# A change to a kernel

A Trainium2 kernel in raw Bass. Each change is traced through the code before it is run; then its result is given, and at the end why.

## The inputs

From the reference program:

~~~python
D_MODEL = 1024
BATCH = 1
SEQ = 256
DEPTH = 1
CHUNK = 64
EPS = 1e-6
ATTN_HEAD_DIM = 64
ATTN_WIDTH = D_MODEL // 2
ATTN_HEADS = ATTN_WIDTH // ATTN_HEAD_DIM
LEFT_CHUNKS = 8
BAND = (LEFT_CHUNKS + 1) * CHUNK
REL_CLIP = 128
N_REL = 2 * REL_CLIP + 1
DN_HEAD_DIM = 128
DN_WIDTH = D_MODEL - ATTN_WIDTH
DN_HEADS = DN_WIDTH // DN_HEAD_DIM
CONV_WIDTH = 4
MIX_WIDTH = ATTN_WIDTH + DN_WIDTH
IN_PROJ_WIDTH = 3 * ATTN_WIDTH + 4 * DN_WIDTH + 2 * DN_HEADS
PEER_HEADS = 8
PEER_KEY_DIM = 256
PEER_HALF = PEER_KEY_DIM // 2
N_KEYS = 128
N_EXPERTS = N_KEYS * N_KEYS
PEER_TOPK = 16
PEER_BLOCK = 128
HG_HEADS = 8
HG_DK = 128
HG_DV = 128
HG_KEY_WIDTH = HG_HEADS * HG_DK
HG_WIDTH = HG_HEADS * HG_DV
SB_HEADS = 16
SB_DH = 64
SB_WIDTH = SB_HEADS * SB_DH
SB_BLOCK = 128
FF_HIDDEN = (8 * D_MODEL + 3 * 256 - 1) // (3 * 256) * 256
IN_SPLITS = (HG_KEY_WIDTH, HG_KEY_WIDTH, HG_WIDTH, HG_WIDTH, SB_WIDTH, SB_WIDTH, SB_WIDTH, D_MODEL, D_MODEL)
IN_WIDTH = sum(IN_SPLITS)
def setup_inputs(seed=0):
    out = dict(first_inputs(seed))
    for name, value in second_inputs(seed + 1).items():
        if name != "x":
            out[name + "_2"] = value
    return out
def setup_inputs(seed=0):
    import zlib
    import numpy as np
    out = dict(_drawn_inputs(seed))
    spreads = {}
    factors = {'norm1_gain': 5.356,
     'attn_q_gain': 8.0,
     'attn_k_gain': 8.0,
     'attn_out_gain': 23.629,
     'dn_a_log': 3.118,
     'dn_out_gain': 7.685,
     'norm2_gain': 10.959,
     'peer_query_gain': 13.057,
     'norm1_gain_2': 3.928,
     'hg_out_norm_2': 107.8,
     'sb_q_norm_2': 40.235,
     'sb_k_norm_2': 36.854,
     'norm2_gain_2': 14.806}
    for name, (base, spread) in spreads.items():
        noise = np.random.default_rng([zlib.crc32(name.encode()), seed]).standard_normal(out[name].shape)
        drawn = base * np.exp(spread * noise) if base else spread * noise
        out[name] = jnp.asarray(drawn.astype(out[name].dtype))
    for name, factor in factors.items():
        out[name] = (out[name] * factor).astype(out[name].dtype)
    return out
~~~

## The kernel

This version passes the check below. Parts that the changes do not touch are left out, as marked.

~~~python
from contextlib import ExitStack
import concourse.bass as bass
from concourse import mybir
F32 = mybir.dt.float32
F32R = mybir.dt.float32r
U32 = mybir.dt.uint32
BF16 = mybir.dt.bfloat16
ALU = mybir.AluOpType
ACT = mybir.ActivationFunctionType
AX = mybir.AxisListType.X
P = 128
D = 1024
KT = D // P
S = 256
# ... lines 15 to 17 left out
SLOTS = 4
SLOT = 2048
# ... lines 20 to 22 left out
O_CONST = 0
# ... lines 24 to 28 left out
O_RING = O_W_LO + BUFFERS * UNIT
O_R = O_RING + SLOTS * SLOT
O_PICKS = O_R + P * S
O_ONE = O_PICKS + 3 * S + 640
O_ST = O_ONE + 2048
WORDS = O_ST + 1024
class Stream:
# ... lines 36 to 48 left out
    def words(self, n, first, count):
# ... lines 50 to 87 left out
class Pieces:
# ... lines 89 to 92 left out
    def __getitem__(self, key):
        _, k, tokens = key
        return self.piece(k)[:, k if k < 2 else (k + 2) % 4, tokens]
def build(nc, A, out):
    with ExitStack() as ctx:
        lead = ctx.enter_context(nc.sbuf_tensor("lead", [P, O_R], F32))
        mem = ctx.enter_context(nc.sbuf_tensor("mem", [P, WORDS - O_R], F32))
# ... lines 100 to 117 left out
        def at(off, *shape):
            n = 1
            for s in shape:
                n *= s
            v = lead[:, off:off + n] if off < O_R else mem[:, off - O_R:off - O_R + n]
            if len(shape) == 2:
                v = v.rearrange("p (a b) -> p a b", b=shape[1])
            elif len(shape) == 3:
                v = v.rearrange("p (a b c) -> p a b c", b=shape[1], c=shape[2])
            return v
        def wide(ap, n):
            return ap.unsqueeze(2).to_broadcast([ap.shape[0], ap.shape[1], n])
# ... lines 130 to 136 left out
        iota = at(O_CONST + 896, P)
# ... lines 138 to 145 left out
        def atr(off, *shape):
            n = shape[0] * (shape[1] if len(shape) > 1 else 1)
# ... lines 148 to 154 left out
            return v.rearrange("p (a b) -> p a b", b=shape[1]) if len(shape) == 2 else v
# ... lines 156 to 177 left out
        FF = A["w_ffn_out_2"].shape[1]
# ... lines 179 to 201 left out
        def split_hi(act, n, g, u, rounds):
# ... lines 203 to 205 left out
            act.copy(w_hi[g % BUFFERS], st.words(n, u * UNIT, UNIT)).then_inc(hi_ready, 1)
        def split_lo(dve, n, g, u, rounds):
            dve.wait_ge(hi_ready, rounds * (UPC * SLOTS) + (g + 1))
            dve.tensor_tensor(w_lo[g % BUFFERS], st.words(n, u * UNIT, UNIT), w_hi[g % BUFFERS].bitcast(F32),
                              ALU.subtract).then_inc(lo_ready, 1)
        def await_unit(pe, g, rounds):
            pe.wait_ge(lo_ready, rounds * (UPC * SLOTS) + (g + 1))
        def three(pe, o, lhs, rhs, start, stop, **kw):
            for i, (a, b) in enumerate(((0, 0), (0, 1), (1, 0))):
# ... lines 215 to 270 left out
        def transposes(pe, pairs):
            for o, i in pairs:
                last = pe.transpose(o, i, ident[0:i.shape[0], 0:i.shape[0]])
# ... lines 274 to 283 left out
        def turned_lo(dve, s_hi, s_lo, b0=0, o_hi=O_X_HI, o_lo=O_X_LO):
            for q in range(4):
                dve.wait_ge(s_hi, b0 + q + 1)
                hi, lo = (atr(o, KT * S)[:, q * 512:(q + 1) * 512] for o in (o_hi, o_lo))
                dve.tensor_tensor(lo, ps[:, b0 + q, :], hi.bitcast(F32), ALU.subtract).then_inc(s_lo, 1)
        x = at(O_R, TT, D)
        O_MODS = O_R + TT * D
# ... lines 291 to 293 left out
        c_wide = at(O_R + P * S + 776 + 3 * D, KT, P // 2)
# ... lines 295 to 309 left out
        O_FILL = O_R + P * S + 776
# ... lines 311 to 316 left out
        late_tiles = [at(O_R + (4 + i) * D, D) for i in range(KT)]
# ... lines 318 to 320 left out
        gate_turned = at(O_R + 4 * D, P)[0:KT]
# ... lines 322 to 354 left out
        def load_gate(eng, row):
            eng.wait_ge(s_grow, 16)
            eng.dma_start(row, gate_rows.to_broadcast([P, D])).then_inc(s_grow, 16)
# ... lines 358 to 366 left out
        class Norm:
# ... lines 368 to 389 left out
            def lo(self, dve, q):
                dve.wait_ge(self.s_hi, 2 * q + 2)
                ks = (2 * q, 2 * q + 1)
                if self.shift is None:
                    for k in ks:
                        dve.scalar_tensor_tensor(out=x_lo[:, k, :], in0=self.bank(k), scalar=self.scale[:, k:k + 1],
                                                 in1=x_hi[:, k, :].bitcast(F32), op0=ALU.mult,
                                                 op1=ALU.subtract).then_inc(self.s_lo, 1)
# ... lines 398 to 401 left out
                for k in ks:
                    dve.wait_ge(self.s_full, k + 1)
                    dve.tensor_tensor(x_lo[:, k, :], self.full[:, k, :], x_hi[:, k, :].bitcast(F32), ALU.subtract)\
# ... lines 405 to 407 left out
        class FirstNorm(Norm):
# ... lines 409 to 428 left out
            def low_part(self, dve, k):
                dve.wait_ge(self.s_hi, k + 1)
                dve.wait_ge(self.s_full, k + 1)
                dve.tensor_tensor(x_lo[:, k, :], self.full[:, k, :], x_hi[:, k, :].bitcast(F32), ALU.subtract)\
                    .then_inc(self.s_lo, 1)
        class Turn:
# ... lines 435 to 448 left out
            def lo(self, dve, q):
                dve.wait_ge(self.s_hi, q + 1)
                dve.tensor_tensor(self.pair(x_lo, q), ps[:, 4 + q, :], self.pair(x_hi, q).bitcast(F32), ALU.subtract)\
# ... lines 452 to 469 left out
        NREL = A["attn_rel_bias"].shape[2]
# ... lines 471 to 484 left out
        with nc.Block() as block:
            n0, g0 = n_in
            @block.sync
            def _(sp):
                sp.dma_start(c_row, A["c"].to_broadcast([P, D])).then_inc(s_c, 16)
# ... lines 490 to 492 left out
                for i, name in enumerate(("attn_q_gain", "attn_k_gain")):
                    for rows in (slice(0, DA), slice(DA, P)):
                        sp.dma_start(qk_gain[rows, i:i + 1], A[name].rearrange("l d -> d l")).then_inc(s_par, 16)
                sp.dma_start(att_gain, A["attn_out_gain"].to_broadcast([P, 512])).then_inc(s_par, 16)
# ... lines 497 to 502 left out
            def _(pool):
# ... lines 504 to 513 left out
                pool.iota(iota, pattern=[[1, P]], base=0, channel_multiplier=0,
# ... lines 515 to 585 left out
            def _(dve):
                def mods(k):
                    dve.wait_ge(landed[n_ada[k] % SLOTS], st.landed_value(n_ada[k]))
                    for i in range(2):
                        v = st.words(n_ada[k], i * D, D)
# ... lines 591 to 614 left out
                dve.tensor_tensor(ba_lo, w_ba, ba_hi.bitcast(F32), ALU.subtract)
# ... lines 616 to 628 left out
                def scaled(tt, first):
                    v = heads(tt, first)
                    dve.tensor_tensor(v, v, wide(tiny[:, 64 + 16 * tt + first:64 + 16 * tt + first + HA], DA), ALU.mult)
# ... lines 632 to 664 left out
            def _(act):
                act.dma_start(taps_rows, A["dn_conv_w"][0].rearrange("i (t c) -> (i t) c", c=P)).then_inc(s_taps, 16)
                act.dma_start(mod_bias, A["b_ada"]).then_inc(s_cols, 16)
                for i, name in enumerate(("norm1_gain", "norm2_gain", "norm1_gain_2", "norm2_gain_2")):
# ... lines 669 to 781 left out
        s_tr, s_ev_v, s_ev_a, s_sc, s_diff, s_exp, s_pt, s_ptv, s_o, s_on, s_osq, s_ostd, s_dv = (
# ... lines 783 to 786 left out
        s_gpre, s_ge, s_gl, s_g, s_gcm, s_ln, s_root = (sem("dn_" + n) for n in (
            "gate_sum", "gate_exp", "gate_ln", "gate", "cumulated", "norm_ln", "norm_roots"))
        with nc.Block() as block:
            @block.sync
            def _(sp):
                sp.dma_start(dn_par[:, 0:4], A["dn_a_log"].to_broadcast([P, 4])).then_inc(s_par_dn, 16)
                sp.dma_start(dn_par[:, 4:8], A["dn_dt_bias"].to_broadcast([P, 4])).then_inc(s_par_dn, 16)
                sp.dma_start(dn_gain, A["dn_out_gain"].to_broadcast([P, P])).then_inc(s_par_dn, 16)
# ... lines 795 to 803 left out
            def _(dve):
                step = Steps(dve, s_dv)
# ... lines 806 to 811 left out
                step(dve.tensor_tensor(by_tile(gc_), ab[:, :, 1, :], dn_par[:, 4:8].unsqueeze(1).to_broadcast([P, TT, HD]), ALU.add))
# ... lines 813 to 816 left out
                for half in range(2):
# ... lines 818 to 820 left out
                    for i, v in enumerate((ps[:, b0 + 2, :].rearrange("p (h t) -> p h t", t=P),
# ... lines 822 to 828 left out
                for b in range(6):
                    dve.wait_ge(s_pt, b + 1)
# ... lines 831 to 834 left out
                step(dve.scalar_tensor_tensor(out=by_tile(g_), in0=by_tile(tmp_), scalar=-1.0,
                                              in1=dn_par[:, 8:12].unsqueeze(1).to_broadcast([P, TT, HD]),
                                              op0=ALU.mult, op1=ALU.mult))
                step(dve.tensor_scalar(g_, g_, -110.0, None, ALU.max))
                dve.tensor_copy(g_wide, wide(g_, P)).then_inc(s_g, 1)
                dve.wait_ge(s_ge, 3)
# ... lines 841 to 845 left out
                for tt in range(TT):
                    dve.tensor_tensor(mix[:, tt, 0:512].rearrange("p (h d) -> p h d", d=DA),
                                      ps[:, 3 + tt, :].rearrange("p (h d) -> p h d", d=DA),
                                      wide(tiny[:, 112 + 8 * tt:120 + 8 * tt], DA), ALU.mult).then_inc(s_on, 1)
# ... lines 850 to 863 left out
            def _(act):
# ... lines 865 to 871 left out
                act.activation(tmp_, tmp_, ACT.Exp, scale=-1.0).then_inc(s_ge, 1)
                act.wait_ge(s_par_dn, 48)
                act.activation(dn_par[:, 8:12], dn_par[:, 0:4], ACT.Exp).then_inc(s_ge, 1)
                act.activation(by_tile(beta_), ab[:, :, 0, :], ACT.Exp, scale=-1.0).then_inc(s_ge, 1)
                for half in range(2):
                    act.wait_ge(s_diff, half + 1)
                    for hd in range(half * 4, half * 4 + 4):
                        b0, n = score_bank[half], hd % 4
                        for i, (a, b, v) in enumerate(((0, P, ps[:, b0 + 2, n * P:(n + 1) * P]),
# ... lines 881 to 888 left out
                act.wait_ge(s_ge, 1)
# ... lines 890 to 897 left out
                act.wait_ge(s_pt, 6)
# ... lines 899 to 904 left out
            def _(pe):
# ... lines 906 to 948 left out
                for b in range(6):
# ... lines 950 to 953 left out
                    transposes(pe, [(ps[:, prob_bank[b], j * P:(j + 1) * P],
                                     prob[:, (4 * b + j) // 3, (4 * b + j) % 3 * P:(4 * b + j) % 3 * P + P])
                                    for j in range(4)]).then_inc(s_pt, 1)
# ... lines 957 to 989 left out
        (s_zero, s_gbias, s_gexp, s_diff, s_dexp, s_beg, s_tk, s_kk, s_L, s_dv) = (sem("dn_" + n) for n in (
            "inverse_cleared", "gate_bias_loaded", "gate_exps", "differences", "decays", "beta_decay",
            "k_transposed", "grams", "lower", "steps"))
        with nc.Block() as block:
# ... lines 994 to 1027 left out
            def _(dve):
                step = Steps(dve, s_dv)
                step(dve.tensor_tensor(Dm, wide(gc_, P), gcB, ALU.subtract))
                dve.tensor_scalar(DT, Dm, -1.0, 0.0, ALU.mult, ALU.min).then_inc(s_diff, 1)
                dve.wait_ge(s_diff, 1)
                dve.tensor_tensor(egk_[:, 0:HD], gcB[:, 0:HD, P - 1], gc_[:, 0:HD], ALU.subtract)
# ... lines 1034 to 1037 left out
                step(dve.tensor_tensor(Dm, Dm, strict_low.unsqueeze(1).to_broadcast([P, U, P]), ALU.mult))
                step(dve.tensor_tensor(Dm, Dm, wide(beta_, P), ALU.mult))
# ... lines 1040 to 1045 left out
                dve.tensor_copy(T, unit_blocks.to_broadcast([P, U, HP]))
                dve.tensor_copy(TI, unit_blocks.to_broadcast([P, U, HP]))
# ... lines 1048 to 1070 left out
        (s_u, s_ue, s_uT, s_w, s_wT, s_st, s_ste, s_wS, s_vn, s_o, s_oe, s_std, s_dv) = (sem("delta_" + n) for n in (
            "u", "u0_copied", "u1_copied", "w", "w_copied", "state", "state_copied", "w_state", "v_new", "out",
            "out_sums", "out_std", "steps"))
        with nc.Block() as block:
# ... lines 1075 to 1078 left out
            def _(pool):
                for i in range(6):
# ... lines 1081 to 1084 left out
                    pool.tensor_tensor(Cm[i % 4], L, lev[:, i:i + 1, 0:HP].to_broadcast([P, U, HP]), ALU.mult)\
                        .then_inc(s_C, 1)
                for tt in range(TT):
                    z3 = zsil[:, tt, :].rearrange("p (h d) -> p h d", d=P)
                    one = pool.tensor_tensor(z3, z3, dn_gain.unsqueeze(1).to_broadcast([P, HD, P]), ALU.mult)
# ... lines 1090 to 1195 left out
            def _(dve):
                step = Steps(dve, s_dv)
                for i in range(6):
                    for a in range(2):
# ... lines 1200 to 1204 left out
                        dve.tensor_tensor(v, v, w, ALU.subtract)
                        v = half_columns(flat_half(TI, a), i, 1)
                        dve.tensor_tensor(v, v, half_columns(ps[:, 4 + a, 0:256], i, 1), ALU.subtract).then_inc(s_T, 1)
# ... lines 1208 to 1222 left out
                dve.tensor_tensor(vnew[:, HD:U, :], vnew[:, HD:U, :], ps[:, 4, :].rearrange("p (u t) -> p u t", t=P),
                                  ALU.subtract).then_inc(s_vn, 1)
# ... lines 1225 to 1323 left out
        acts = at(O_R, P, S)
        CLEAR = 83
        O_Q = O_R + CLEAR * S
# ... lines 1327 to 1343 left out
        assert O_M + 4608 <= O_R + P * S
        pickT = at(O_PICKS, 3, S)
        (s_ld, s_qa, s_qv, s_sq, s_std, s_qn, s_kt, s_kto, s_t, s_tv, s_ta, s_sc, s_scv, s_sca, s_dv) = (
# ... lines 1347 to 1350 left out
        with nc.Block() as block:
# ... lines 1352 to 1355 left out
            def _(sp):
                sp.dma_start(x_spill, at(O_R, TT * D)).then_inc(s_sp, 16)
                sp.dma_start(keys[:, 0, :], A["peer_sub_keys_1"][0]).then_inc(s_ld, 16)
                sp.dma_start(keys[:, 1, :], A["peer_sub_keys_2"][0]).then_inc(s_ld, 16)
                sp.dma_start(q_gain, A["peer_query_gain"].to_broadcast([P, KD])).then_inc(s_ld, 16)
# ... lines 1361 to 1388 left out
                        pe.wait_ge(s_ta, 4)
                    for j in range(4):
                        u = 4 * b + j
                        mm = pe.matmul(ps[:, b, j * P:(j + 1) * P], qT[:, u % 16, u // 16 * P:(u // 16 + 1) * P],
                                       keysT[:, u % 2, :], start=True, stop=True)
                    mm.then_inc(s_sc, 1)
            @block.vector
            def _(dve):
                step = Steps(dve, s_dv)
                def scale(c):
                    dve.wait_ge(s_std, c + 1)
                    inv = tiny[:, 64 + 4 * c:68 + 4 * c]
                    step(dve.reciprocal(inv, tiny[:, 32 + 4 * c:36 + 4 * c]))
                    for i in range(4):
                        tt, hd = i // 2, 2 * c + i % 2
                        v = qrows[:, tt, hd * KD:(hd + 1) * KD]
                        one = dve.scalar_tensor_tensor(out=v, in0=v, scalar=inv[:, i:i + 1], in1=q_gain,
                                                       op0=ALU.mult, op1=ALU.mult)
                    one.then_inc(s_qn, 1)
                def beside(c, u):
                    if c == 1 and u == 6:
                        dve.wait_ge(s_ld, 48)
                    if c and u == 7:
                        scale(c - 1)
                norm_los(dve, norm2, n_query)
                split_groups(dve, split_lo, 3, n_query, 4, lambda c: dve.tensor_copy(
                    qrows[:, 0, c * 512:(c + 1) * 512], ps[:, c % 2 * 4, :]).then_inc(s_qv, 1), beside, AHEAD)
                dve.wait_ge(s_kt, 1)
                dve.tensor_copy(keysT, ps[:, 6, 0:256].rearrange("p (a n) -> p a n", n=P)).then_inc(s_kto, 1)
                scale(3)
                for b in range(0, 8, 2):
                    dve.wait_ge(s_t, b + 1)
                    dve.tensor_copy(qT[:, 2 * b:2 * b + 2, :], ps[:, b, :].rearrange("p (a t) -> p a t", t=S)).then_inc(s_tv, 1)
                for b in range(0, 8, 2):
                    dve.wait_ge(s_sc, b + 1)
                    dve.tensor_copy(score[:, 4 * b:4 * b + 4, :], ps[:, b, :].rearrange("p (a t) -> p a t", t=P)).then_inc(s_scv, 1)
            @block.scalar
            def _(act):
                def roots(c):
                    act.wait_ge(s_qa, c + 1)
                    act.wait_ge(s_qv, c + 1)
                    for i in range(4):
                        tt, hd, n = i // 2, 2 * c + i % 2, 4 * c + i
                        act.activation(at(O_Q - 4096 + n * KD, KD), qrows[:, tt, hd * KD:(hd + 1) * KD], ACT.Square,
                                       accum_out=tiny[:, n:n + 1]).then_inc(s_sq, 1)
                    act.wait_ge(s_sq, 4 * c + 4)
                    act.activation(tiny[:, 32 + 4 * c:36 + 4 * c], tiny[:, 4 * c:4 * c + 4], ACT.Sqrt, bias=eps,
                                   scale=1.0 / KD).then_inc(s_std, 1)
                def beside(c, u):
                    if c and u == 6:
                        roots(c - 1)
                norm_his(act, norm2, n_query)
                split_groups(act, split_hi, 4, n_query, 4, lambda c: act.copy(
                    qrows[:, 1, c * 512:(c + 1) * 512], ps[:, c % 2 * 4 + 1, :]).then_inc(s_qa, 1), beside, AHEAD)
                roots(3)
                for b in range(1, 8, 2):
                    act.wait_ge(s_t, b + 1)
                    act.copy(qT[:, 2 * b:2 * b + 2, :], ps[:, b, :].rearrange("p (a t) -> p a t", t=S)).then_inc(s_ta, 1)
                for b in range(1, 8, 2):
                    act.wait_ge(s_sc, b + 1)
                    act.copy(score[:, 4 * b:4 * b + 4, :], ps[:, b, :].rearrange("p (a t) -> p a t", t=P)).then_inc(s_sca, 1)
        query_sems = retired()
        GT = 4
        NB4 = S // GT
        GATE0 = 20
        BT = 2 * GT
        NB8 = S // BT
# ... lines 1456 to 1472 stand in the diff
        n0, g0 = n_down
        DG = P // 4
        n1, g1 = n_up
        (s_xsum, s_xsq, s_ld, s_rd0, s_rd1, s_pr, s_ah, s_al, s_rows, s_udv) = (sem("up_" + n) for n in (
            "x_rows", "x_squares", "x_loaded", "acts_loaded0", "acts_loaded1", "weights", "weights_hi", "weights_lo",
            "rows_done", "steps"))
        s_rd = (s_rd0, s_rd1)
        s_late, s_gate, s_gt, s_gtc, s_grow = (sem(n) for n in (
            "late_tiles_loaded", "gate_column", "gate_turned", "gate_turned_out", "gate2_row"))
        x_back = at(O_R + TT * D, TT, D)
        got = [at(o, 1024) for o in (O_ONE, O_ST)]
        UG = P // 4
        expert_sems = retired()
        a_hi, a_lo = ([atr(first, 1024)] + [atr(rest + q % 2 * 1024, 1024) for q in range(1, UG)]
                      for first, rest in ((O_ONE + 1024, O_X_HI), (O_PICKS, O_X_LO)))
        with nc.Block() as block:
# ... lines 1489 to 1495 stand in the diff
            def _(sp):
                st.issue(sp, n_up[0] + 24)
                sp.wait_ge(s_pr, 12)
                for i in range(KT):
                    load_late(sp, i)
                    st.issue(sp, n_up[0] + 26 + 2 * i)
                st.issue(sp, n_in2a[0])
                sp.wait_ge(s_pr, 10)
                sp.dma_start(at(O_R + TT * D, TT * D), x_spill).then_inc(s_ld, 16)
                st.issue(sp, n_in2a[0] + SLOTS)
            @block.tensor
            def _(pe):
                def gates(n):
                    pe.wait_ge(s_o1, n + 1)
                    pe.wait_ge(s_o2, n + 1)
                    if n >= 2:
                        pe.wait_ge(s_ge, 2 * n - 2)
# ... lines 1513 to 1520 stand in the diff
                    if c >= 2:
                        pe.wait_ge(s_G, c - 1)
                    for k in range(KT):
                        u = KT * c + k
                        await_unit(pe, g0 + u, 0)
                        parts = [w[(g0 + u) % BUFFERS] for w in (w_hi, w_lo)]
                        for m in range(4):
                            ms = slice(m * P, (m + 1) * P)
                            for i, (a, b) in enumerate(((0, 0), (0, 1), (1, 0))):
                                mm = pe.matmul(ps[:, c % 2 * 2 + m // 2, m % 2 * S:(m % 2 + 1) * S], parts[a][:, ms],
                                               (x_hi, x_lo)[b][:, k, :], start=k == 0 and i == 0 and m % 2 == 0,
                                               stop=k == KT - 1 and i == 2, skip_group_check=True)
                        mm.then_inc(unit_used, 1)
                        if u == KT * GATE0 - 2:
                            pe.wait_ge(s_gn, 1)
                            transposes(pe, [(psf[:, 2048 + (i * TT + tt) * P:2048 + (i * TT + tt + 1) * P],
                                             pickT[:, i, tt * P:(tt + 1) * P])
                                            for i in range(3) for tt in range(TT)]).then_inc(s_t, 1)
                        if u in slot_of:
                            gates(slot_of[u])
                def half(i, tt):
                    tile, c = divmod(i, 2)
                    q = tile // 4
                    ts = slice(tile % 4 * S + tt * P, tile % 4 * S + (tt + 1) * P)
                    return three(pe, ps[:, 4 + 2 * tt + c, :], [v[q][:, ts] for v in (a_hi, a_lo)],
                                 [w[(g1 + i) % BUFFERS] for w in (w_hi, w_lo)], tile == 0, tile == P - 1)
                pe.wait_ge(s_ge, NB4)
                for i in range(2 * P - 4):
                    if i % 8 == 0:
                        pe.wait_ge(s_al, i // 8 + 1)
                    await_unit(pe, g1 + i, 0)
                    half(i, 0)
                    half(i, 1).then_inc(unit_used, 1)
                    if i == 8 * 29:
                        pe.wait_ge(s_gate, 1)
                        transposes(pe, [(ps[0:KT, 0, 0:P], mod_cols[:, 5 * KT:6 * KT])]).then_inc(s_gt, 1)
                for i in range(2 * P - 4, 2 * P):
                    await_unit(pe, g1 + i, 0)
                    mm = half(i, 0)
                mm.then_inc(s_rows, 1)
                for i in range(2 * P - 4, 2 * P):
                    half(i, 1).then_inc(unit_used, 1)
            @block.scalar
            def _(act):
                def gelu(c):
                    act.wait_ge(unit_used, used_value(g0 + KT * c + 7))
                    if c:
                        act.wait_ge(s_st, 16 * c)
                    act.activation(staged, psf[:, c % 2 * 1024:(c % 2 + 1) * 1024], ACT.Gelu).then_inc(s_G, 1)
                def store(c):
                    act.wait_ge(s_G, c + 1)
                    act.dma_start(act_spill[:, c * 1024:(c + 1) * 1024], staged).then_inc(s_st, 16)
                def load_acts(q):
                    if q >= 2:
                        act.wait_ge(s_al, q - 1)
                    act.dma_start(got[q % 2], act_spill[:, q * 1024:(q + 1) * 1024]).then_inc(s_rd[q % 2], 16)
                def weights_hi(q):
                    act.wait_ge(s_pr, q + 1)
                    if q >= 2:
                        act.wait_ge(unit_used, used_value(g1 + 8 * q - 9))
                    act.copy(a_hi[q], got[q % 2]).then_inc(s_ah, 1)
                def gate_out(b):
                    act.wait_ge(s_gm, b + 1)
                    act.copy(G[:, :, b * GT:(b + 1) * GT],
                             ps[:, 4 + b % 4, :].rearrange("p (t i) -> p i t", i=P)).then_inc(s_ge, 1)
                for u in range(KT * DG):
                    split_hi(act, n0 + u // UPC, g0 + u, u % UPC, 0)
                    if u % 8 == 3 and u > 8:
                        gelu(u // 8 - 1)
                    if u % 8 == 4 and u > 8:
                        store(u // 8 - 1)
                    if u == KT * GATE0 - 5:
                        act.wait_ge(s_route, 1)
                        act.activation(pickT[:, 2, :], pickT[:, 2, :], ACT.Exp).then_inc(s_e, 1)
                    if u - 5 in slot_of:
# ... lines 1596 to 1602 stand in the diff
                for i in range(3):
                    split_hi(act, n1, g1 + i, i, 0)
                gelu(DG - 1)
                store(DG - 1)
                for i in range(3, 2 * P):
                    split_hi(act, n1 + i // UPC, g1 + i, i % UPC, 0)
                    q = i // 8
                    if i == 3:
                        act.wait_ge(s_st, 16 * DG)
                        load_acts(1)
                    if i % 8 == (3 if q else 6) and q + 1 < UG:
                        weights_hi(q + 1)
                    if i % 8 == 7 and q + 2 < UG:
                        load_acts(q + 2)
                load_roots(act)
                norm_roots(act, h, x, s_xsq, s_xsum)
            @block.vector
            def _(dve):
                step = Steps(dve, s_dv)
                u32 = lambda ap: ap.bitcast(U32)
                def top16(values, top, where, rows):
                    for r in rows:
                        one = dve.max(top[:, r, 0:8], values[:, r, :])
                        yield
                    step(one)
                    for r in rows:
                        one = dve.max_index(u32(where[:, r, 0:8]), top[:, r, 0:8], values[:, r, :])
                        yield
                    step(one)
                    for r in rows:
                        one = dve.match_replace(values[:, r, :], top[:, r, 0:8], values[:, r, :], -3.0e38)
                        yield
                    step(one)
                    for r in rows:
                        one = dve.max(top[:, r, 8:16], values[:, r, :])
                        yield
                    step(one)
                    for r in rows:
                        one = dve.max_index(u32(where[:, r, 8:16]), top[:, r, 8:16], values[:, r, :])
                        yield
                    step(one)
                def routing():
                    yield from top16(score, best, best_at, range(TT * 2 * NH))
                    step(dve.tensor_copy(best_ix, u32(best_at)))
                    yield
                    for tt in range(TT):
                        for hd in range(NH):
                            a = best[:, tt * 16 + 2 * hd, :]
                            b = best[:, tt * 16 + 2 * hd + 1, :]
                            one = dve.tensor_tensor(cand[:, tt * NH + hd, :].rearrange("p (a b) -> p a b", b=TOP), wide(a, TOP),
                                                    b.unsqueeze(1).to_broadcast([P, TOP, TOP]), ALU.add)
                            yield
                    step(one)
                    yield from top16(cand, picked, picked_at, range(TT * NH))
                    for tt in range(TT):
                        at_ = u32(at(O_V + 1792 + tt * P, P))
                        step(dve.tensor_scalar(u32(part_u[:, 0, :]), at_, 4, None, ALU.logical_shift_right))
                        step(dve.tensor_scalar(u32(part_u[:, 1, :]), at_, 15, None, ALU.bitwise_and))
                        step(dve.tensor_copy(part_of, u32(part_u)))
                        yield
                        eq = at(O_M, P, TOP)
                        for half in range(2):
                            step(dve.tensor_tensor(eq, wide(part_of[:, half, :], TOP),
                                                   iota[:, 0:TOP].unsqueeze(1).to_broadcast([P, P, TOP]), ALU.is_equal))
                            for _ in range(5):
                                yield
                            for hd in range(NH):
                                e3 = eq[:, hd * TOP:(hd + 1) * TOP, :]
                                ix = best_ix[:, tt * 16 + 2 * hd + half, :]
                                one = dve.tensor_tensor(e3, e3, ix.unsqueeze(1).to_broadcast([P, TOP, TOP]), ALU.mult)
                                yield
                            step(one)
                            step(dve.tensor_reduce(pickT[:, half, tt * P:(tt + 1) * P], eq, AX, ALU.add))
                            for _ in range(5):
                                yield
                        pk = picked[:, tt * NH:(tt + 1) * NH, :]
                        step(dve.tensor_tensor(pickT[:, 2, tt * P:(tt + 1) * P].rearrange("p (h j) -> p h j", j=TOP), pk,
                                               pk[:, :, 0:1].to_broadcast([P, NH, TOP]), ALU.subtract))
                    dve.drain().then_inc(s_route, 1)
                def gate_parts():
                    dve.wait_ge(s_t, 1)
                    gate = psf[:, 2048 + 2 * S:2048 + 3 * S]
                    dve.tensor_copy(key_of.rearrange("p a b -> p (a b)"), psf[:, 2048:2048 + 2 * S])
                    step(dve.tensor_copy(gate_part[:, 0, :], gate))
# ... lines 1687 to 1710 stand in the diff
                    if u == KT * GATE0 - 6:
                        for _ in route:
                            pass
                    if u == KT * GATE0 - 3:
                        dve.wait_ge(s_e, 1)
                        g3 = pickT[:, 2, :].rearrange("p (a j) -> p a j", j=TOP)
                        step(dve.tensor_reduce(tiny[:, 0:16], g3, AX, ALU.add))
                        step(dve.reciprocal(tiny[:, 16:32], tiny[:, 0:16]))
# ... lines 1719 to 1743 stand in the diff
                    if i % 8 == (1 if q else 5) and q + 1 < UG:
                        weights(q + 1)
                    if i % 8 == (5 if q else 7) and q + 1 < UG:
                        weights_lo(q + 1)
                    if i % 8 == 7 and 20 <= q < 20 + KT:
                        late_mod(dve, q - 20)
                    if i == 8 * 28 + 4:
                        gates = mod_cols[:, 5 * KT:6 * KT]
                        dve.wait_ge(s_mod, 4 * KT)
                        dve.tensor_tensor(gates, gates, mod_bias[:, 5 * KT:6 * KT], ALU.add).then_inc(s_gate, 1)
                    if i == 8 * 29 + 4:
                        dve.wait_ge(s_gt, 1)
                        dve.tensor_copy(gate_turned, ps[0:KT, 0, 0:P]).then_inc(s_gtc, 1)
                dve.wait_ge(s_ld, 16)
                dve.wait_ge(s_grow, 32)
                for tt in range(TT):
                    if tt == 0:
                        dve.wait_ge(s_rows, 1)
                    else:
                        dve.wait_ge(unit_used, used_value(g1 + 2 * P - 1))
                    step(dve.tensor_tensor(x[:, tt, :], psf[:, 2048 + tt * D:2048 + (tt + 1) * D], gate2, ALU.mult))
                    dve.tensor_tensor(x[:, tt, :], x[:, tt, :], x_back[:, tt, :], ALU.add).then_inc(s_xsum, 1)
        O_F = O_R + TT * D
        qfT = at(O_F, 16, S)
        O_P2 = O_F + 16 * S
        N_P2 = 7 * D
        p2 = at(O_P2, TT, N_P2)
        O_W = O_P2 + TT * N_P2
        norm3 = Norm("norm1_2", h, x, gain_cols[:, 2, :])
        HH = 8
        NB = HH * S
        Z = [at(o, HH, S) for o in (O_W, O_W + NB, O_W + 2 * NB, O_W + 6 * NB + 128)]
        ZB = len(Z)
        cum = Z[0]
        kx = at(O_W + 3 * NB, HH, S)
        sT = at(O_W + 4 * NB, 2 * HH, P)
        cross = at(O_W + 5 * NB, HH, P)
        lev = at(O_W + 5 * NB + HH * P, 7, P)
        logits = at(O_W + 5 * NB + HH * P + 7 * P, P)[0:16]
        O_L = O_W + 6 * NB
        lbT = at(O_L, 6, HH)
        qk_col = at(O_L + 48, 3, 16)[0:64]
        hg_col = at(O_L + 96, HH)
        sq = [at(O_L + 128 + NB + i * D, D) for i in range(2)]
        assert O_L + 128 + 2 * NB <= WORDS
        q3, f3 = qfT[:, 0:HH, :], qfT[:, HH:2 * HH, :]
        SD = 64
        std2 = tiny[:, 64:128]
        GH = 4
        GROUPS = D // SD // GH
        GW = GH * SD
        qkT = [at(O_W + i * 2 * GH * S, 2 * GH, S)[0:SD] for i in range(2)]
        O_ZT = O_W + 2 * 2 * GH * S
        zT, spl = ([at(O_ZT + (2 * n + i) * GH * 384, GH, 384) for i in range(2)] for n in range(2))
        assert O_ZT + 4 * GH * 384 <= O_W + 5 * NB
        mixed = at(O_W, TT, D)
        n0, g0 = n_in2a
        G_V, G_H, G_S, G_END = 4, 6, 14, 18
        P2_BLOCK = [0, 1] + list(range(4, 10)) + [2, 3] + list(range(10, 14))
        V_H, V_S, V_W, V_END = (KT * c for c in (G_H, G_S, G_END, G_END + 2))
        norm_hg = Norm("hg_out", p2[:, :, 0:D], None, hg_col, bank0=0)
        (s_bank_v, s_bank_a, s_par, s_lv, s_lt, s_lm, s_le, s_sg, s_f, s_kx, s_ln, s_scan, s_zero) = (
            sem("proj2_" + n) for n in (
                "bank_out_dve", "bank_out_act", "params", "level_steps", "logits_transposed", "logits_shifted",
                "logits_exp", "sigmoids", "forget", "inputs", "log_forget", "cumulated", "scores_zero"))
        s_lb = sem("proj2_logits_out")
        (s_d, s_e, s_z, s_m, s_p, s_dv, s_cross, s_o, s_oc, s_osq, s_ostd, s_oinv, s_gate) = (
# ... lines 1811 to 1813 left out
        (s_col, s_sq, s_sum, s_std, s_rstd, s_qkn, s_tr, s_ev_v, s_ev_a, s_sc, s_zc, s_abs, s_exp, s_sln, s_sp, s_r, s_df,
         s_w, s_wm, s_h, s_hc, s_sig) = (
            sem("stick_" + n) for n in (
                "gain_columns", "qk_squares", "qk_sums", "qk_std", "qk_inverse_std", "qk_normed", "transposed", "qkT_dve",
                "qkT_act", "scores", "scores_copied", "abs", "exp", "ln", "softplus", "sums_after", "log_weights",
                "weights", "weights_masked", "heads", "heads_copied", "mix_gates"))
        with nc.Block() as block:
# ... lines 1821 to 1823 left out
            def _(sp):
                sp.dma_start(logits, A["lb_logits_2"].rearrange("l (k p) -> (l k) p", p=P)).then_inc(s_par, 16)
                sp.dma_start(hg_col, A["hg_out_norm_2"]).then_inc(s_par, 16)
                for i, name in enumerate(("sb_q_norm_2", "sb_k_norm_2")):
# ... lines 1828 to 1835 left out
            def _(pe):
# ... lines 1837 to 1887 left out
                def turn(j):
# ... lines 1889 to 1897 left out
                    for b in range(4):
                        pairs = []
                        for u in (2 * b, 2 * b + 1):
                            col = (2 + u // GH) * D + j * GW + u % GH * SD
                            pairs += [(ps[0:SD, 4 + b, (u % 2) * S + tt * P:(u % 2) * S + (tt + 1) * P],
                                       p2[:, tt, col:col + SD]) for tt in range(TT)]
                        transposes(pe, pairs).then_inc(s_tr, 1)
# ... lines 1905 to 2010 left out
            def _(dve):
                step = Steps(dve, s_dv)
                def unit(v):
                    split_lo(dve, n0 + v // UPC, g0 + v, v % UPC, 0)
                def inputs(u):
                    if u == 6:
# ... lines 2017 to 2020 left out
                        step(dve.tensor_tensor(lbT[:, 0, :], lbT[:, 0, :], lbT[:, 2, :], ALU.subtract))
                        dve.tensor_tensor(lbT[:, 1, :], lbT[:, 1, :], lbT[:, 2, :], ALU.subtract).then_inc(s_lm, 1)
# ... lines 2023 to 2039 left out
                    elif u == 14:
                        dve.wait_ge(s_kx, 1)
                        dve.wait_ge(s_ln, 1)
                        for hd in range(HH):
                            one = dve.tensor_tensor_scan(f3[:, hd, :], ones[:, 0:1].to_broadcast([P, S]), cum[:, hd, :], 0.0,
                                                         ALU.mult, ALU.add)
                        one.then_inc(s_scan, 1)
                def exponents(i, part):
# ... lines 2048 to 2053 left out
                    ref = c[:, :, 0, s_ - 1:s_].to_broadcast([P, NB // (2 * s_), s_])
                    if part == 0:
                        dve.tensor_tensor(e[:, :, 1, :], c[:, :, 1, :], ref, ALU.subtract).then_inc(s_d, 1)
                    else:
                        dve.tensor_tensor(e[:, :, 0, :], ref, c[:, :, 0, :], ALU.subtract).then_inc(s_d, 1)
                def scale(i, part):
                    e, q, k = (halves(v, 1 << i) for v in (Z[i % ZB], q3, kx))
                    if part == 0:
# ... lines 2062 to 2065 left out
                def take(i):
                    dve.wait_ge(s_m, i + 1)
                    if i == 0:
                        dve.wait_ge(s_zero, 1)
                        step(dve.copy_predicated(sT, ident.bitcast(U32).unsqueeze(1).to_broadcast([P, 2 * HH, P]),
                                                 psf[:, 2048:4096].rearrange("p (u t) -> p u t", t=P)))
                    else:
# ... lines 2073 to 2075 left out
                        step(dve.copy_predicated(later(sT), mask.unsqueeze(1).to_broadcast([P, 2 * HH, P // (2 * s_), s_]),
# ... lines 2077 to 2088 left out
                def normed(i):
                    tt, half = i % 2, i // 2
                    v = p2[:, tt, (2 + half) * D:(3 + half) * D].rearrange("p (h d) -> p h d", d=SD)
                    dve.tensor_tensor(v, v, wide(std2[:, 32 * tt + 16 * half:32 * tt + 16 * half + 16], SD), ALU.mult)\
# ... lines 2093 to 2110 left out
                def softplus(j):
# ... lines 2112 to 2114 left out
                    for c in (0, S):
                        one = dve.tensor_tensor(v[:, :, c:c + P], v[:, :, c:c + P],
                                                strict_up.unsqueeze(1).to_broadcast([P, GH, P]), ALU.mult)
                    one.then_inc(s_sp, 1)
                def log_weights(j):
                    dve.wait_ge(s_r, j + 1)
                    v = zT[j % 2]
                    step(dve.tensor_tensor(v, v, ps[:, 4:8, 0:384], ALU.subtract))
                    dve.tensor_scalar(v, v, 0.0, None, ALU.min).then_inc(s_df, 1)
                def mask(j):
                    dve.wait_ge(s_w, j + 1)
                    for c in (0, S):
                        v = zT[j % 2][:, :, c:c + P]
                        one = dve.tensor_tensor(v, v, strict_up.unsqueeze(1).to_broadcast([P, GH, P]), ALU.mult)
# ... lines 2129 to 2133 left out
                def gated():
# ... lines 2135 to 2162 left out
                for v in range(V_S, V_W):
# ... lines 2164 to 2179 left out
                    elif s == 11:
                        gated()
# ... lines 2182 to 2230 left out
            def _(act):
# ... lines 2232 to 2287 left out
                def weights(j):
                    act.wait_ge(s_df, j + 1)
                    act.activation(zT[j % 2], zT[j % 2], ACT.Exp).then_inc(s_w, 1)
# ... lines 2291 to 2313 left out
                for v in range(V_S, V_W):
# ... lines 2315 to 2341 left out
                    elif s == 19:
                        weights(0)
# ... lines 2344 to 2347 left out
                    elif s == 27:
                        exp_part(2)
                        weights(1)
# ... lines 2351 to 2360 left out
                for v in range(V_W + 4, V_END):
                    s = v - V_S
                    if s == 36:
                        size(3)
                        exp_part(3)
                        weights(2)
# ... lines 2367 to 2369 left out
                    elif s == 44:
                        weights(3)
# ... lines 2372 to 2395 left out
        with nc.Block() as block:
# ... lines 2397 to 2452 left out
            def _(dve):
# ... lines 2454 to 2466 left out
                def low_part(c):
                    t, n, _ = tiles(c)
                    dve.wait_ge(s_fh, c - GA + 1)
                    dve.tensor_tensor(ff_lo.piece(t), ff[:, t:t + n, :], ff_hi.piece(t).bitcast(F32),
                                      ALU.subtract).then_inc(s_fl, 1)
# ... lines 2472 to 2493 left out
def kernel(**inputs):
# ... lines 2495 to 2499 left out
    for name in NAMES:
# ... lines 2501 to 2516 left out
        A[name] = nc.dram_tensor(f"in_{name}", a.shape, mybir.dt.from_np(a.dtype), kind="ExternalInput").ap()
# ... lines 2518 to 2521 left out
~~~

## The check

Each version is built for the chip and then run in the instruction-level simulator with its race detector on. The run must end, and the outputs must be finite and agree with the reference within bounds. A version can fail by a data race, a semaphore race, a deadlock, NaN or inf, wrong values, a read of memory that it has not written, or a refusal by the build. The simulator fills memory that was never written with NaN and refuses most reads of bytes that still belong to an earlier tile.

## Change 1, to the kernel above

~~~diff
--- before.py
+++ after.py
@@ -1456,17 +1456,16 @@
         slot_of = {8 * GATE0 + 1 + 11 * n // 4: n for n in range(NB8)}
         staged = at(O_ST, 1024)
         G = at(O_R, P, S)
-        def half_words(v, *shape):
-            v = v.bitcast(BF16)
-            return v.rearrange("p (a b) -> p a b", b=shape[1]) if len(shape) == 2 else v
-        iota8 = half_words(at(O_ONE, 512), P, BT)
-        keys1 = [G[:, :, S - 8:S - 4].bitcast(BF16), half_words(at(O_ONE + 512, 512), P, BT)]
-        gated_hi = [G[:, :, S - 4:S].bitcast(BF16), half_words(at(O_ONE + 1024, 512), P, BT)]
-        gated_mid = half_words(at(O_ONE + 1536, 512), P, BT)
-        gated_lo = half_words(at(O_PICKS + S, 512), P, BT)
+        def pairs(words):
+            return words.bitcast(BF16).rearrange("p (a e b) -> p a e b", e=P, b=2)
+        key_pairs = at(O_PICKS, P).bitcast(BF16).rearrange("p (e b) -> p e b", b=2)
+        key_pairs = key_pairs.unsqueeze(1).to_broadcast([P, BT // 2, P, 2])
+        plain = G[:, :, S - 4:S].bitcast(BF16).rearrange("p e (a b) -> p a e b", b=2)
+        keys1 = [pairs(at(O_ONE + 512 * i, 512)) for i in range(2)]
+        gated = [pairs(at(o, 512)) for o in (O_ONE + 1024, O_ONE + 1536, O_PICKS + S)]
         gate_rest = at(O_PICKS, S)
-        key_of = half_words(at(O_PICKS + 3 * S, S), 2, S)
-        gate_part = half_words(at(O_PICKS + 4 * S, 3 * S // 2), 3, S)
+        key_of = at(O_PICKS + 3 * S, S).bitcast(BF16).rearrange("p (a b) -> p a b", b=S)
+        gate_part = at(O_PICKS + 4 * S, 3 * S // 2).bitcast(BF16).rearrange("p (a b) -> p a b", b=S)
         (s_G, s_st, s_route, s_dv, s_e, s_gn, s_t, s_pt, s_o1, s_o2, s_gm, s_ge) = (sem("experts_" + n) for n in (
             "gelu", "acts_stored", "routed", "steps", "exp", "normed", "picks_transposed", "key_numbers", "onehot1",
             "gated_parts", "gate_product", "gate_out"))
@@ -1489,7 +1488,6 @@
             @block.gpsimd
             def _(pool):
                 nc.clear_and_free_semaphores(query_sems)
-                pool.tensor_copy(iota8, iota.unsqueeze(2).to_broadcast([P, P, BT])).then_inc(s_pt, 1)
                 store_gate(pool)
                 load_gate(pool, gate2)
             @block.sync
@@ -1513,8 +1511,9 @@
                     for j in range(BT):
                         b = 2 * n + j // GT
                         o = ps[:, 4 + b % 4, j % GT * P:(j % GT + 1) * P]
-                        for i, part in enumerate((gated_hi[n % 2], gated_mid, gated_lo)):
-                            mm = pe.matmul(o, keys1[n % 2][:, :, j], part[:, :, j], start=i == 0, stop=i == 2)
+                        for i, part in enumerate(gated):
+                            mm = pe.matmul(o, keys1[n % 2][:, j // 2, :, j % 2], part[:, j // 2, :, j % 2],
+                                           start=i == 0, stop=i == 2)
                         if j % GT == GT - 1:
                             mm.then_inc(s_gm, 1)
                 for c in range(DG):
@@ -1596,7 +1595,7 @@
                         gate_out(2 * slot_of[u - 5])
                     if u - 6 in slot_of:
                         gate_out(2 * slot_of[u - 6] + 1)
-                    if u == KT * DG - 3:
+                    if u == KT * DG - 5:
                         act.wait_ge(s_gm, NB4)
                         load_acts(0)
                 weights_hi(0)
@@ -1687,24 +1686,31 @@
                     step(dve.tensor_tensor(gate_rest, gate, gate_part[:, 0, :], ALU.subtract))
                     step(dve.tensor_copy(gate_part[:, 1, :], gate_rest))
                     step(dve.tensor_tensor(gate_part[:, 2, :], gate_rest, gate_part[:, 1, :], ALU.subtract))
-                    dve.wait_ge(s_pt, 1)
+                    step(dve.tensor_copy(at(O_PICKS, P).bitcast(BF16).rearrange("p (e b) -> p e b", b=2), wide(iota, 2)))
                 def tokens(v, n):
-                    return v[:, n * BT:(n + 1) * BT].unsqueeze(1).to_broadcast([P, P, BT])
+                    return v[:, n * BT:(n + 1) * BT].rearrange("p (a b) -> p a b", b=2).unsqueeze(2)                        .to_broadcast([P, BT // 2, P, 2])
                 def onehots(n):
                     if n >= 2:
                         dve.wait_ge(s_gm, 2 * n - 2)
-                    dve.tensor_tensor(keys1[n % 2], iota8, tokens(key_of[:, 0, :], n), ALU.is_equal).then_inc(s_o1, 1)
+                    dve.tensor_tensor(keys1[n % 2], key_pairs, tokens(key_of[:, 0, :], n), ALU.is_equal).then_inc(s_o1, 1)
+                    if n >= 1:
+                        dve.wait_ge(s_o2, n)
                     step.done += 1
-                    dve.tensor_tensor(gated_hi[n % 2], iota8, tokens(key_of[:, 1, :], n), ALU.is_equal).then_inc(s_dv, 1)
+                    dve.tensor_tensor(plain, key_pairs, tokens(key_of[:, 1, :], n), ALU.is_equal).then_inc(s_dv, 1)
                     return step.done
-                def gate_low(n, made, i, out):
-                    if i == 1:
-                        dve.wait_ge(s_dv, made)
-                        if n >= 1:
-                            dve.wait_ge(s_gm, 2 * n)
-                    return dve.tensor_tensor(out, gated_hi[n % 2], tokens(gate_part[:, i, :], n), ALU.mult)
+                def gated_keys(n, i):
+                    return dve.tensor_tensor(gated[i], plain, tokens(gate_part[:, i, :], n), ALU.mult)
+                def weights(q):
+                    dve.wait_ge(s_rd[q % 2], 16 * (q // 2 + 1))
+                    dve.tensor_tensor(got[q % 2], got[q % 2], at(O_R + q * 1024, 1024), ALU.mult).then_inc(s_pr, 1)
+                def weights_lo(q):
+                    dve.wait_ge(s_ah, q + 1)
+                    dve.tensor_tensor(a_lo[q], got[q % 2], a_hi[q].bitcast(F32), ALU.subtract).then_inc(s_al, 1)
                 route = routing()
                 for u in range(KT * DG):
+                    if u == KT * DG - 1:
+                        dve.wait_ge(s_ge, NB4)
+                        weights(0)
                     split_lo(dve, n0 + u // UPC, g0 + u, u % UPC, 0)
                     for _ in range(3 if u % 4 == 3 else 2):
                         next(route, None)
@@ -1719,25 +1725,20 @@
                         dve.tensor_tensor(g3, g3, wide(tiny[:, 16:32], TOP), ALU.mult).then_inc(s_gn, 1)
                     if u == KT * GATE0:
                         gate_parts()
+                    if u - 2 in slot_of:
+                        gated_keys(slot_of[u - 2], 2).then_inc(s_o2, 1)
+                    if u - 1 in slot_of:
+                        n = slot_of[u - 1]
+                        dve.wait_ge(s_dv, made)
+                        if n >= 1:
+                            dve.wait_ge(s_gm, 2 * n)
+                        gated_keys(n, 0)
+                        gated_keys(n, 1)
                     if u in slot_of:
                         made = onehots(slot_of[u])
-                    if u - 1 in slot_of:
-                        gate_low(slot_of[u - 1], made, 1, gated_mid)
-                    if u - 2 in slot_of:
-                        n = slot_of[u - 2]
-                        gate_low(n, made, 2, gated_lo)
-                        gate_low(n, made, 0, gated_hi[n % 2]).then_inc(s_o2, 1)
+                weights_lo(0)
                 step = Steps(dve, s_udv)
-                def weights(q):
-                    dve.wait_ge(s_rd[q % 2], 16 * (q // 2 + 1))
-                    dve.tensor_tensor(got[q % 2], got[q % 2], at(O_R + q * 1024, 1024), ALU.mult).then_inc(s_pr, 1)
-                def weights_lo(q):
-                    dve.wait_ge(s_ah, q + 1)
-                    dve.tensor_tensor(a_lo[q], got[q % 2], a_hi[q].bitcast(F32), ALU.subtract).then_inc(s_al, 1)
-                dve.wait_ge(s_ge, NB4)
-                weights(0)
                 split_lo(dve, n1, g1, 0, 0)
-                weights_lo(0)
                 for i in range(1, 2 * P):
                     split_lo(dve, n1 + i // UPC, g1 + i, i % UPC, 0)
                     q = i // 8
~~~

### Trace

1. The hunks in order.
   - Views: `key_pairs` (O_PICKS, 128 words), `plain` (tail of `G`), `keys1` (O_ONE, +512), `gated` (O_ONE+1024, +1536, O_PICKS+256). `key_of` and `gate_part` keep their places.
   - Pool: the `iota8` copy and its `s_pt` increment go.
   - PE `gates`: new indices `[:, j // 2, :, j % 2]` and a single set of `gated`.
   - ACT: `load_acts(0)` moves from u=253 to u=251.
   - DVE: `gate_parts` builds the key pairs. `onehots` waits on `s_o2`. `gated_keys` replaces `gate_low`. `weights(0)` moves to u=255, and the slot branches are reordered.
   - DVE: `weights_lo(0)` moves ahead of the first `n1` split.

2. Shapes. `pairs` turns 512 words into 1024 bf16, split (a e b) with e=128 and b=2, so a=4=BT//2. `tokens` takes 8 columns to [P,4,2], then [P,4,1,2], broadcast to [P,4,128,2]. `key_pairs` goes from [P,128,2] to the same shape. `plain` goes from [P,128,8] to [P,4,128,2] with element steps 2, 512, 1. Each operand has three free dims; `copy_predicated(later(sT), ...)` already takes a [P, 16, ., s_] operand of that rank. The Trainium skill gives `tensor_tensor` three 3-D patterns, which fits. Token 8n+j sits at a=j//2, b=j%2, which is what PE reads. A bf16 start at an odd element is still 2-byte aligned.

3. Word layout. O_PICKS holds 1408 words. `key_pairs` is 0..127, `gate_rest` 0..255, `gated[2]` 256..767, `key_of` 768..1023, `gate_part` 1024..1407. O_ONE holds 2048: `keys1` takes 0..1023 and `gated[0..1]` 1024..2047. The only overlap among them is `key_pairs` with `gate_rest`.

4. Does writing `key_pairs` destroy a live `gate_rest`? Its last reader is `step(dve.tensor_tensor(gate_part[:, 2, :], gate_rest, ...))`, issued as a step just before. The new copy is also a step. `pickT` row 0 underneath was read by the transposes, and `dve.wait_ge(s_t, 1)` covers them. Values 0..127 are exact in bf16. The body of `Steps` is left out; its uses read as increment-then-wait. `iota` is in the constant area, and the routing reads it no later than u=154.

5. Is anything left waiting on `s_pt`? The only wait, `dve.wait_ge(s_pt, 1)`, is removed along with the only increment of this tuple's `s_pt`. An unused semaphore remains. Pool goes straight to `store_gate`.

6. Slots. 161+11n//4 gives 161, 163, 166, 169, 172, 174, ..., with n=31 at 246. The smallest gap is 2. At u=163 the branches run in this order: `gated_keys(0, 2)` with s_o2=1, the u-1 test (162, no slot), then `onehots(1)`. Thus `plain` is rewritten after its last reader is issued, and `dve.wait_ge(s_o2, n)` with n=1 waits for that reader's completion. The two earlier reads of `plain` sit in front of it in the Vector FIFO.

7. Is `made` the right value for each n? `onehots(0)` runs at 161 and its value is used at 162. `onehots(1)` runs at 163 and is used at 164. No second `onehots` comes between, since gaps are at least 2. By u+2 the `s_dv` wait is already satisfied for `gated_keys(n, 2)`.

8. Can DVE overwrite operands that PE still reads? `keys1[n % 2]` is rewritten after `s_gm` ≥ 2n-2, which means groups 0..n-2 are complete; for n=2 that is 2, group 0. The single-buffered `gated` set is rewritten after `s_gm` ≥ 2n: n=1 waits for 2, n=16 for 32, n=31 for 62, so group n-1 is complete. `gated_keys(n, 2)` comes later on the same engine. PE waits for `s_o1` and `s_o2` ≥ n+1, the latter raised by the last of the three products.

9. Does the single buffering create a cycle? DVE at u_n+1 waits for PE's `gates(n-1)`. That needs unit u_{n-1}, `s_o2` ≥ n (DVE at u_{n-1}+2, which is at most u_n and is issued first) and `s_ge` ≥ 2n-4 (ACT at u_{n-3}+6). For n=1 the chain is DVE 164, PE after 161, DVE 163. For n=31 it is DVE 247, PE after unit 243 (n=30), DVE 245. All of them point backwards.

10. `plain` against `gate_out`. `plain` occupies token columns 252..255 of `G`, and only `gate_out(63)` writes those. It waits for s_gm=64, whose matmuls waited for s_o2=32, the last read of `plain`. `gate_out(62)` writes 248..251, now unused by `keys1`. Routing scratch in `G` is finished by u=154, before the first write of `plain` at 161.

11. The moved load. ACT at 251: `gate_out(62)` first, then `wait_ge(s_gm, 64)`. Both increments, 63 and 64, belong to `gates(31)`, after PE unit 246. That needs s_ge=60, where `gate_out(59)` is ACT at 240+6=246, and s_o2=32 from DVE at 248; ACT has already split 248. The wait can be met. The DMA writes O_ONE..+1023, which is `keys1`; its last reader is covered by s_gm=64. Chunk 0 of the spill is stored, as `gelu(c)` has waited for `s_st`.

12. The moved `weights(0)`. DVE at 255 waits for s_ge=64. ACT reaches `gate_out(63)` at 252 without needing unit 255. The product reads the first 1024 words of `G`, all complete, after s_rd0=16. `load_acts(2)` waits for s_al=1, so no other DMA can meet that 16. After the loop ACT waits for s_pr=1 and copies into O_ONE+1024, the old `gated[0..1]`; ACT already waited for s_gm=64. DVE raises `s_pr` before its split 255, so PE's last unit and ACT are not in a ring.

13. `weights_lo(0)` waits for s_ah=1, raised before ACT's `n1` splits. It overwrites O_PICKS 0..1023. `key_pairs` and `key_of` were last read by `onehots(31)`, which was waited for through `made`. `gated[2]` was last read by PE, and s_ge=64 seen by DVE carries s_gm=64. PE reads `a_lo[0]` only after s_al=1.

14. Names. `weights` and `weights_lo` are defined before the loop and serve the later calls too. The later `pairs` and `gated` in the program are locals of other functions. No printed line still uses `half_words` or `iota8`.

15. Weighing. The riskiest new access is the single `plain` buffer in the tail of `G`, rewritten each slot; `dve.wait_ge(s_o2, n)` closes it, with s_gm=64 before `gate_out(63)`. No step reached a fault. What remains is doubt about left-out builder details, so the forecast is that the version passes.

Verdict before the run: it passes the check (chance of passing: 88 in 100).

### Result

The version passed the check. It also gave the right result on a Trainium2 chip.

## Why change 1 passed

A near version deadlocked:

~~~text
DeadlockException: Deadlock detected!
simulate(): machine quiescent with 47 timeline(s) still parked — deadlock:
  core 0 I-10088: parked on SemWait { wait: SyncWait { sync_type: semaphore, id: 106, ant_name: Some("unit_used"), wait_mode: sem_ge_imm, wait_value: Some(271), wait_reg: None }, receive_overhead_ns: 8 }
  core 0 I-11911: parked on SemWait { wait: SyncWait { sync_type: semaphore, id: 127, ant_name: Some("experts_gated_parts"), wait_mode: sem_ge_imm, wait_value: Some(1), wait_reg: None }, receive_overhead_ns: 7 }
[cut]
~~~

From that version to this one:

~~~diff
--- before.py
+++ after.py
@@ -1726,6 +1726,6 @@
                     if u == KT * GATE0:
                         gate_parts()
-                    if u in slot_of:
-                        made = onehots(slot_of[u])
+                    if u - 2 in slot_of:
+                        gated_keys(slot_of[u - 2], 2).then_inc(s_o2, 1)
                     if u - 1 in slot_of:
                         n = slot_of[u - 1]
@@ -1735,6 +1735,6 @@
                         gated_keys(n, 0)
                         gated_keys(n, 1)
-                    if u - 2 in slot_of:
-                        gated_keys(slot_of[u - 2], 2).then_inc(s_o2, 1)
+                    if u in slot_of:
+                        made = onehots(slot_of[u])
                 weights_lo(0)
                 step = Steps(dve, s_udv)
~~~

The place most likely to break is the single `plain` buffer. `onehots(n)` rewrites it only after `dve.wait_ge(s_o2, n)`, and `s_o2` is raised by the Vector engine itself, in `gated_keys(slot_of[u - 2], 2).then_inc(s_o2, 1)`. Slots start at 161 and 163, so at u=163 both branches run in the same trip. Here the `u - 2` branch stands first: slot 0's last product is issued and raises `s_o2` to 1, then `onehots(1)` waits for 1. At wider gaps the increment falls in an earlier trip.

The near version puts `made = onehots(slot_of[u])` first and the `u - 2` branch last. At u=163 Vector waits for `s_o2` ≥ 1 ahead of the only instruction that can raise it. The message shows I-11911 parked on "experts_gated_parts", the name of `s_o2`, at 1. Two waits fit: Vector's in `onehots(1)`, or TensorE's `pe.wait_ge(s_o2, n + 1)` in `gates(0)`; the message does not say which. The wait on `unit_used` at 271 is likely a follower.

The deciding rule comes from the code: an in-order instruction stream cannot pass a wait whose increment it issues later.

The trace in hindsight. The forecast was right. Step 6 decided it: it ran u=163 and put `gated_keys(0, 2)` before `onehots(1)`. Step 9 added that DVE's u_{n-1}+2 "is at most u_n and is issued first", which is the order the near version reverses.

The recounted slots 161, 163, 166, ..., 243, 246, the `s_gm` values and the word ranges hold.

Step 4 rested on the left-out body of `Steps`. Step 2 leaned on another instruction's operand rank besides the Trainium skill's VectorE scalar-operands page. The pass in the simulator and on the chip settles both doubts for this version.

To carry over. When one engine both raises and waits on a semaphore from different branches of one software-pipelined loop, run the smallest slot gap, where the branches meet in one trip, and check that the increment is issued before the wait.
